# A change to a kernel

A Trainium2 kernel in Tile. Each change is traced through the code before it is run; then its result is given, and at the end why.

## The inputs

From the reference program:

~~~python
D_MODEL = 1024
BATCH = 1
SEQ = 1024
DEPTH = 1
SSM_WIDTH = D_MODEL // 2
SSM_GROUP = 16
SSM_GROUPS = SSM_WIDTH // SSM_GROUP
SSM_STATE = 64
SSM_CHUNK_MAX = 512
DT_MIN = 1e-3
DT_MAX = 1e-1
ATTN_HEADS = 8
HEAD_DIM = 64
ATTN_WIDTH = ATTN_HEADS * HEAD_DIM
IDX_HEADS = 8
IDX_DIM = 64
IDX_SCALE = (IDX_HEADS * IDX_DIM) ** -0.5
TOPK_MAX = 256
Q_BLOCK = 128
RMS_EPS = 1e-6
IN_WIDTHS = (
    SSM_WIDTH,
    SSM_WIDTH,
    ATTN_WIDTH,
    HEAD_DIM,
    HEAD_DIM,
    ATTN_WIDTH,
    IDX_HEADS * IDX_DIM,
    IDX_DIM,
    IDX_HEADS,
    D_MODEL,
    D_MODEL,
)
IN_COLS = sum(IN_WIDTHS)
IN_SPLITS = tuple(int(s) for s in np.cumsum(IN_WIDTHS)[:-1])
D_MIX = 2 * D_MODEL
D_ATT = D_MIX // 2
ATT_HEAD_DIM = 64
ATT_HEADS = D_ATT // ATT_HEAD_DIM
ATT_STEPS = 128
DILATIONS = (1, 4, 16)
D_SSM = D_MIX - D_ATT
SSM_HEAD_DIM = 64
SSM_HEADS = D_SSM // SSM_HEAD_DIM
SSM_GROUPS_2 = 2
SSM_STATE_2 = 128
CONV_WIDTH = 4
CHUNK = 128
NORM_EPS = 1e-5
def setup_inputs(seed=0):
    out = dict(first_inputs(seed))
    for name, value in second_inputs(seed + 1).items():
        if name != "x":
            out[name + "_2"] = value
    return out
def setup_inputs(seed=0):
    import zlib
    import numpy as np
    out = dict(_drawn_inputs(seed))
    spreads = {}
    factors = {'norm_g': 8.0,
     'b_mod': 8.0,
     'a_re': 64.0,
     'a_im': 64.0,
     'b_re': 64.0,
     'b_im': 64.0,
     'c_re': 64.0,
     'c_im': 64.0,
     'log_dt': 64.0,
     'b_glu': 50.274,
     'conv_b_2': 3.46,
     'ln_b_2': 2.676}
    for name, (base, spread) in spreads.items():
        noise = np.random.default_rng([zlib.crc32(name.encode()), seed]).standard_normal(out[name].shape)
        drawn = base * np.exp(spread * noise) if base else spread * noise
        out[name] = __import__('jax').numpy.asarray(drawn.astype(out[name].dtype))
    for name, factor in factors.items():
        out[name] = (out[name] * factor).astype(out[name].dtype)
    return out
~~~

## The kernel

This version passes the check below. Parts that the changes do not touch are left out, as marked.

~~~python
import math
from heapq import heappop, heappush
import numpy as np
import concourse.bass as bass
import concourse.tile as tile
from concourse import mybir
F32 = mybir.dt.float32
F32R = mybir.dt.float32r
I32 = mybir.dt.int32
AF = mybir.ActivationFunctionType
OP = mybir.AluOpType
PSUM = bass.MemoryType.PSUM
# ... lines 13 to 29 left out
    mult = ((d >= 0) & (d <= 128)).astype(np.int64) + ((d >= 0) & (d % 4 == 0) & (d <= 512)) + ((d >= 0) & (d % 16 == 0))
# ... lines 31 to 48 left out
class Sched:
# ... lines 50 to 56 left out
    def spawn(self, gen, prio, *deps):
        t, done = Task(), Ev()
        self.n += 1
        def body():
            for d in deps:
                yield d
            r = yield from gen
            del self.live[t.seq]
            self.fire(done)
            return r
        t.gen, t.prio, t.seq, t.eng, t.name = body(), prio, self.n, None, gen.__name__
        self.live[t.seq] = t
        t.t = self.now()
        self.resume(t, None)
        return done
    def fire(self, ev):
        ev.need -= 1
        ev.last = max(ev.last, self.now())
        if ev.need:
            return
        ev.t = ev.last
        ws, ev.waiting = ev.waiting, []
        for w in ws:
            w.t, w.eng = max(w.t + AFTER[w.eng], ev.t), None
            self.resume(w, None)
    def release(self, slots, item):
        if slots.waiting:
            slots.waiting.sort(key=lambda w: (w.prio, w.seq))
            w = slots.waiting.pop(0)
            w.t, w.eng = max(w.t + AFTER[w.eng], self.now()), None
            self.resume(w, item)
        else:
            self.n += 1
            heappush(slots.free, (self.now(), self.n, item))
# ... lines 91 to 186 left out
def cost_act(name, a, k):
    c = (0.052 if a[1].space == PSUM else 0.095) + size(a[0]) * 0.000833
    for x in ("scale", "bias", "accum_out"):
# ... lines 190 to 223 left out
class Act:
    def __init__(self, hi, lo, kper=None, tper=None):
        self.parts, self.kper, self.tper, self.ready = (hi, lo), kper, tper, None
# ... lines 227 to 241 left out
class Kernel:
# ... lines 243 to 246 left out
    def run(self, upto):
        tc, I, out, dbg, nc = self.tc, self.I, self.out, self.dbg, self.nc
        SC = Sched()
        SC.log = dbg.get("_log")
        P = Port("PE", nc.tensor, cost_pe)
        V = Port("DVE", nc.vector, cost_dve)
        A = Port("Activation", nc.scalar, cost_act)
        G = Port("Pool", nc.gpsimd, cost_pool)
        Q = Port("DMA", nc.sync, cost_dma)
        spawn, fire, release = SC.spawn, SC.fire, SC.release
        guards = []
        cnt = [0]
        def nm(base):
            cnt[0] += 1
            return f"{base}_{cnt[0]}"
        def open_(name, side="left", **kw):
            g = tc.tile_pool(name=name, bufs=1, side=side if "space" not in kw else None, reuse_waits="tile", **kw)
            guards.append((name, g))
            return g.__enter__()
        def close(*names):
            for n in names:
                i = max(j for j, (m, _) in enumerate(guards) if m == n)
                guards.pop(i)[1].__exit__(None, None, None)
        def mark(label):
            if "_marks" in dbg:
                dbg["_marks"].append((int(nc.get_next_instruction_name().split("-")[1]), label))
        def f(ap):
            return ap.bitcast(F32) if ap.dtype == F32R else ap
        def slots(pool, n, shape, dt=F32, tag="s"):
            return Slots([pool.tile(shape, dt, name=nm(tag), tag=nm(tag)) for _ in range(n)])
        def page(pool, shape, dt, tag, bufs):
            return pool.tile(shape, dt, name=nm(tag), tag=tag, bufs=bufs)
        def join(evs):
            for e in evs:
                yield e
        def run_all(gens, prio):
            return [spawn(g, prio) for g in gens]
        pD = open_("D", space=DRAM)
        ps = open_("ps", space=PSUM)
        pC = open_("C")
        pW = open_("W")
        GB = slots(ps, 3, [128, 512], tag="g")
        SB = slots(ps, 2, [128, 512], tag="s")
        TB = slots(ps, 2, [128, 512], tag="t")
        OB = slots(ps, 1, [128, 512], tag="o")
        WS = Slots([tuple(pW.tile([128, 8, 264], F32R, name=nm(x), tag=nm(x)) for x in ("wh", "wl")) for _ in range(2)])
        RAW = slots(pW, 2, [128, 8, 128], tag="raw")
        cst = pC.tile([128, 912], F32, name="cst")
        ident, tri, cm2 = cst[:, 0:128], cst[:, 128:256], cst[:, 256:512]
        selB, ones, negT = cst[:, 512:640], cst[:, 640:768], cst[:, 768:896]
        eye = cst[:, 896:912]
        gs = pC.tile([128, 16], F32, name="gs")
        sc = pC.tile([128, 8], F32, name="sc")
        c1 = pC.tile([128, 128], F32, name="c1")
        wis, rho_c, dtr = c1[:, 0:64].rearrange("p (t h) -> p t h", h=8), c1[:, 64:96], c1.rearrange("p (c h) -> p c h", h=16)
        def dram(name, shape):
            return pD.tile(shape, F32, name=name)
        def mms(psum, lhs_rhs, first=True, last=True, **k):
            n = len(lhs_rhs)
            return [P.matmul(psum, a, b, start=first and i == 0, stop=last and i == n - 1, **k) for i, (a, b) in enumerate(lhs_rhs)]
        def gemm_t(w, m0, m, act, kt, t0, psum):
            hi, lo = w
            for k in range(kt):
                yield act.wait(k, t0)
                yield mms(psum[:m], [(a[:, k, m0:m0 + m], act.get(b, k, t0, 512)) for a, b in ((hi, 0), (hi, 1), (lo, 0))],
                          k == 0, k == kt - 1)
        def gemm_r(w, act, kt, t0, psum, step=1, n=256):
            hi, lo = w
            for k in range(kt):
                yield act.wait(k, t0)
                if step > 1:
                    yield act.wait(k, 512)
                yield mms(psum[:, 0:n], [(act.get(b, k, t0, 128, step), a[:, k, 0:n]) for a, b in ((hi, 0), (hi, 1), (lo, 0))],
                          k == 0, k == kt - 1)
        def tile_t(w, m0, m, act, kt, t0, evac):
            yield act.wait(0, t0)
            b = yield GB
            yield from gemm_t(w, m0, m, act, kt, t0, b)
            yield 1
            yield from evac(b)
            release(GB, b)
        def tile_r(w, act, kt, t0, evac, step=1, n=256):
            yield act.wait(0, t0)
            b = yield GB
            yield from gemm_r(w, act, kt, t0, b, step, n)
            yield 1
            yield from evac(b[:, 0:n])
            release(GB, b)
        def wjob(src, kt, cols, use, lo="G", deps=()):
            return src.rearrange("(k p) n -> p k n", p=128), kt, cols, use, lo, deps
        def wsplit(src, kt, c0, n, raw, box, got, o, eng):
            r = raw[:, 0:kt, 0:n]
            yield Q.dma_start(r, src[:, :, c0:c0 + n])
            yield got
            hi, lo = (x[:, 0:kt, o:o + n] for x in box[0])
            yield A.activation(hi, r, AF.Copy)
            if eng == "G":
                yield G.tensor_tensor(lo, r, f(hi), op=OP.subtract)
            else:
                yield (V.tensor_tensor(lo, r, f(hi), op=OP.subtract), G.tensor_tensor(lo, r, f(hi), op=OP.subtract))
            release(RAW, raw)
        def wuse(slot, w, evs, use, prio):
            yield from join(evs)
            yield from join(run_all(use(w), prio))
            release(WS, slot)
        def wstream(jobs, base):
            for n, (src, kt, cols, use, lo, deps) in enumerate(jobs):
                yield from join(deps)
                prio = base + 10 * n if n > 1 else [1, 2][n]
                yield prio
                if cols is None:
                    raw = yield RAW
                    spawn(use(raw), prio)
                    continue
                evs, o, box, got = [], 0, [], Ev()
                for i, (c0, c) in enumerate(cols):
                    if i == (2 if n >= 40 else 0):
                        box.append((yield WS))
                        fire(got)
                    raw = yield RAW
                    evs.append(spawn(wsplit(src, kt, c0, c, raw, box, got, o, lo), prio))
                    o += c
                if not box:
                    box.append((yield WS))
                    fire(got)
                spawn(wuse(box[0], box[0], evs, use, max(prio, 12)), prio)
        def two(c0):
            return (c0, 128), (c0 + 128, 128)
        def copies(dst, src):
            return A.activation(dst, src, AF.Copy), V.tensor_copy(dst, src)
        def newton_rsqrt(y, yi, t, u):
            yield V.tensor_scalar(yi, u.bitcast(I32), 1, None, op0=OP.logical_shift_right)
            yield V.tensor_scalar(yi, yi, -1.0, float(0x9ef759df), op0=OP.mult, op1=OP.add)
            for _ in range(3):
                if y.shape[1] == 1:
                    yield V.scalar_tensor_tensor(t, y, u, y, op0=OP.mult, op1=OP.mult)
                else:
# ... lines 384 to 386 left out
        def rsqrt(pool, ss, n, mul, eps, tag="n"):
            u, t = (pool.tile([128, n], F32, name=nm("nv"), tag=f"{tag}{j}") for j in range(2))
            yi = pool.tile([128, n], I32, name=nm("ni"))
            yield V.tensor_scalar(u, ss, -0.5 * mul, -0.5 * eps, op0=OP.mult, op1=OP.add)
            y = yi.bitcast(F32)
            yield from newton_rsqrt(y, yi, t, u)
            return y
# ... lines 394 to 396 left out
        X = {}
# ... lines 398 to 406 left out
        def load(dst, src):
            yield Q.dma_start(dst, src)
        def start():
# ... lines 410 to 414 left out
            ss = st.tile([128, 8], F32, name="ss")
            U4 = X["U"].rearrange("c (u g) s p -> u c (g s p)", u=4)
            xt = [st.tile([128, 1024], F32, name=nm("xt")) for _ in range(6)] + [U4[j] for j in range(2)]
            xT = [st.tile([128, 4, 1024], F32, name=nm("xT")) for _ in range(2)]
            junk, vrow = xT[1][:, 0:2, 512:1024], xT[1][0:32, 3, 896:1024]
            wmts = Slots([st.tile([128, 8, 256], F32, name=nm("wmt"), tag=nm("wmt")) for _ in range(2)]
# ... lines 421 to 425 left out
            il = spawn(load(ident, I["cst"][:, 0:128]), -2)
            xl = [spawn(load(xt[t], x[t * 128:(t + 1) * 128]), [-1, -1, -1, -1, 3, 3, 3, 3][t]) for t in range(8)]
            cs = spawn(load(cst[:, 128:912], I["cst"][:, 128:912]), 0)
            xdone = [[Ev() for _ in range(8)] for _ in range(2)]
            def silu_c():
                yield from join(vl)
                yield il
                b = yield TB
                yield P.transpose(b[:, 0:32], vrow, ident[0:32, 0:32])
                yield V.tensor_copy(vcol, b[:, 0:32])
                release(TB, b)
# ... lines 437 to 439 left out
            def square(t):
                yield xl[t]
                yield A.activation(junk, xt[t].rearrange("p (a n) -> p a n", a=2), AF.Square, accum_out=ss[:, t:t + 1])
            def rows(hf, sq):
                yield from join(sq)
                rs = yield from rsqrt(st, ss[:, 4 * hf:4 * hf + 4], 4, 1.0 / D, 1e-6)
# ... lines 446 to 453 left out
            def trans(t, kh):
                bank = (SB, GB)[t % 2] if t < 4 else TB
                b = yield bank
                yield [P.transpose(b[:, k * 128:(k + 1) * 128], xt[t][:, (kh * 4 + k) * 128:(kh * 4 + k + 1) * 128], ident)
# ... lines 458 to 461 left out
            def mod(k, wmt, evs):
                yield from join(evs)
                yield sc_
                bank = yield TB
                b = bank
                yield [P.matmul(b[32 * (q % 4):32 * (q % 4) + 32, 256 * u:256 * u + 256], sc[:, q:q + 1].to_broadcast([128, 32]), wmt[u][:, q, :],
# ... lines 468 to 474 left out
                yield [P.matmul(b[:, j:j + 1], mrow[:, j * 128:(j + 1) * 128], selB[:, 0:1], start=True, stop=True) for j in range(4)]
# ... lines 476 to 479 left out
                release(TB, bank)
# ... lines 481 to 483 left out
            def h_tile(k, hf):
# ... lines 485 to 489 left out
                yield A.activation(h, xk, AF.Identity, bias=sh, scale=sg)
# ... lines 491 to 494 left out
            sq = [spawn(square(t), 1 if t < 4 else 7) for t in range(8)]
            for hf in range(2):
                spawn(rows(hf, sq[4 * hf:4 * hf + 4]), 1)
# ... lines 498 to 508 left out
        def gate_part(j):
            def use(raw):
# ... lines 511 to 514 left out
                b = yield TB
                yield [P.matmul(b[32 * (q % 4):32 * (q % 4) + 32, 0:128], sc[:, q:q + 1].to_broadcast([128, 32]), raw[:, q, :], start=(q < 4),
# ... lines 517 to 521 left out
                release(TB, b)
                yield bl
                b = yield TB
                yield P.matmul(b[0:1, 0:128], selB[:, 0:1], t[:, 0:128], start=True, stop=True)
                yield V.tensor_tensor(t[0:1, 256:384], b[0:1, 0:128], t[0:1, 128:256], op=OP.add)
                release(TB, b)
# ... lines 528 to 530 left out
            return I["w_mod"][0], 8, None, use, "G", ()
# ... lines 532 to 557 left out
        def index_pools():
            yield st_done
            pR, pK = open_("R"), open_("K")
# ... lines 561 to 565 left out
            X["qi"] = [[ix.tile([128, 1024], F32R, name=nm("qi")) for _ in range(2)] for _ in range(2)]
# ... lines 567 to 586 left out
        def wi_rows(hf, w):
            b = yield TB
            yield [P.transpose(b[:, t * 8:(t + 1) * 8], w[0:8, t * 128:(t + 1) * 128], ident[0:8, 0:8]) for t in range(4)]
            release(X["pj"], w)
            yield V.tensor_copy(wis[:, 4 * hf:4 * hf + 4].rearrange("p t h -> p (t h)"), b[:, :32])
            release(TB, b)
# ... lines 593 to 595 left out
        def qi_use(ch):
# ... lines 597 to 606 left out
            def second(w):
                return [tile_t(w, 128 * c2, 128, hT, 8, hf * 512, qi_evac(2 + c2, hf)) for c2 in range(2) for hf in range(2)]
# ... lines 609 to 653 left out
        def xa_use(ch):
            def one(w, c2, hf):
                j = 2 * ch + c2
# ... lines 657 to 664 left out
                yield from tile_t(w, c2 * 128, 128, hT, 8, hf * 512, evac)
            return lambda w: [one(w, c2, hf) for c2 in range(2) for hf in range(2)]
        def kv_use(w):
# ... lines 668 to 674 left out
            def rows(hf, v):
                b = yield TB
                yield [P.transpose(b[:, t * 64:(t + 1) * 64], v[0:64, t * 128:(t + 1) * 128], ident[0:64, 0:64]) for t in range(4)]
                release(X["pj"], v)
                yield A.activation(X["va"][:, 4 * hf:4 * hf + 4].rearrange("p t d -> p (t d)"), b[:, 0:256], AF.Copy)
                release(TB, b)
# ... lines 681 to 685 left out
        def q_use(ch):
# ... lines 687 to 690 left out
            def one(w, c2, hf):
                c = 2 * ch + c2
# ... lines 693 to 699 left out
                yield from tile_t(w, c2 * 128, 128, hT, 8, hf * 512, evac)
            return lambda w: [one(w, c2, hf) for c2 in range(2) for hf in range(2)]
        def gates(dst, evs, ch, silu):
            def one(w, c2, hf):
                k = 2 * ch + c2
# ... lines 705 to 714 left out
                yield from tile_t(w, c2 * 128, 128, hT, 8, hf * 512, evac)
            return lambda w: [one(w, c2, hf) for c2 in range(2) for hf in range(2)]
# ... lines 717 to 720 left out
        def exp_acc(pool, x, n, p=None):
            xc, k, r, ki = (pool.tile([128, n], I32 if j == 3 else F32, name=nm("ex"), tag=f"ex{j}") for j in range(4))
            if p is None:
                p = pool.tile([128, n], F32, name=nm("exp"))
# ... lines 725 to 738 left out
        def s5_pre():
            yield ix_open
            sp = open_("sp", "right")
            def col(n, tag=None):
                return sp.tile([128, n], F32, name=nm("sc"), tag=tag or nm("sc"))
# ... lines 744 to 746 left out
            ls.append(spawn(load(ldt, I["log_dt"].to_broadcast([128, 32])), 5))
            yield from join(ls)
            b = yield TB
            yield [P.transpose(b[:, d * 32:(d + 1) * 32], stg[:, d, :], ident[0:32, 0:32]) for d in range(2)]
            aa = col(64)
            yield V.tensor_copy(aa, b[:, :64])
            release(TB, b)
# ... lines 754 to 762 left out
            c2 = float(np.float32(round((2 * math.pi - c1) * 2 ** 20) / 2 ** 20))
            c3 = 2 * math.pi - c1 - c2
            yield V.scalar_tensor_tensor(r, t1, -c1, ph, op0=OP.mult, op1=OP.add)
            yield V.scalar_tensor_tensor(r, t1, -c2, r, op0=OP.mult, op1=OP.add)
# ... lines 767 to 779 left out
            for m in (1, 2, 4):
                yr, yi = (pw[:, d, m, None, :].to_broadcast([128, m, 32]) for d in (0, 1))
# ... lines 782 to 812 left out
            lo = sp.tile([128, 2, 16, 32], F32, name="lo")
# ... lines 814 to 826 left out
            for tb, n in ((lo, 16), (hi, 8)):
# ... lines 828 to 830 left out
                while m < n:
                    yr, yi = (un[:, d, None, :].to_broadcast([128, m, 32]) for d in (0, 1))
# ... lines 833 to 859 left out
            yield tt(G, dsk, eye[:, None, :].to_broadcast([128, 8, 16]), dcol[:, :, None].to_broadcast([128, 8, 16]), OP.mult)
            outs = []
            def store(dst, src):
                outs.append(spawn(load(dst, src), 6))
                return outs[-1]
            for q in range(8):
                gq = slice(4 * q, 4 * q + 4)
                if q % 4 == 0:
                    br = sp.tile([128, 2, 16, 16], F32, name=nm("br"), tag="br")
                    v = [I[n][0][4 * q:4 * q + 16].rearrange("g n p -> n g p") for n in ("b_re", "b_im")]
                    ls = [spawn(load(br[h:h + 64, d], v[s]), 5) for h, d, s in ((0, 0, 0), (64, 0, 1), (0, 1, 1), (64, 1, 0))]
                if q % 2 == 0:
                    cc = sp.tile([128, 2, 2, 64], F32, name=nm("cc"), tag="cc")
                    cr8, ci8 = (I[n][0][4 * q:4 * q + 8].rearrange("g p n -> (g p) n") for n in ("c_re", "c_im"))
                    lc = [spawn(load(cc[:, d, u], src), 5) for d, u, src in ((0, 0, cr8), (0, 1, ci8), (1, 0, ci8), (1, 1, cr8))]
                tab = [sp.tile([128, 4, 8, 16], F32, name=nm("tab"), tag=f"tab{j}") for j in range(2)]
                wk9 = sp.tile([128, 4, 9, 16], F32, name=nm("wk"), tag="wk")
                wk = wk9[:, :, 0:8]
                hv = [hi[:, d, :, gq].rearrange("p a g -> p g a")[:, :, :, None].to_broadcast([128, 4, 8, 16]) for d in (0, 1)]
                lv = [lo[:, d, :, gq].rearrange("p a g -> p g a")[:, :, None, :].to_broadcast([128, 4, 8, 16]) for d in (0, 1)]
# ... lines 880 to 887 left out
                if q % 4 == 0:
# ... lines 889 to 891 left out
                    b4 = sp.tile([128, 2, 16, 16], F32, name=nm("bb"), tag="bb")
                    w = sp.tile([128, 16, 16], F32, name=nm("bw"), tag="bw")
                    crb = cr[:, gh][:, :, None].to_broadcast([128, 16, 16])
                    cib = ci[:, gh][:, :, None].to_broadcast([128, 16, 16])
# ... lines 896 to 902 left out
                mbt = sp.tile([128, 4, 8, 16], F32, name=nm("mbt"), tag="mbt")
                pv = [pd[:, d, :, gq].rearrange("p t g -> p g t")[:, :, :, None].to_broadcast([128, 4, 8, 16]) for d in (0, 1)]
                bv = [bb[:, d][:, :, None, :].to_broadcast([128, 4, 8, 16]) for d in (0, 1)]
# ... lines 906 to 908 left out
                def flip(q, mbt):
                    yield 1.5
                    b = yield TB
                    yield [P.transpose(b[:, g * 128:(g + 1) * 128], mbt[:, g].rearrange("p s c -> p (s c)"), ident) for g in range(4)]
                    mbx = sp.tile([128, 4, 192], F32, name=nm("mbx"), tag="mbx")
# ... lines 914 to 916 left out
                    release(TB, b)
                    spawn(fire_after([store(mb_d[q], mbx)], mb_ev[q]), 6)
                fl = spawn(flip(q, mbt), 7)
                if q % 2 == 0:
# ... lines 921 to 924 left out
                    b = yield TB
                    yield [P.transpose(b[:, d * 128:(d + 1) * 128], cc[:, d].rearrange("p u n -> p (u n)"), ident) for d in range(2)]
                    ct = sp.tile([128, 2, 8, 16], F32, name=nm("ct"), tag="ct")
                    yield A.activation(ct.rearrange("p d g c -> p (d g c)"), b[:, 0:256], AF.Copy)
                    release(TB, b)
                ov = sp.tile([128, 4, 9, 16], F32, name=nm("ov"), tag="ov")
                pv = [pw[:, d, 0:9, gq].rearrange("p t g -> p g t")[:, :, :, None].to_broadcast([128, 4, 9, 16]) for d in (0, 1)]
                cv = [ct[:, d, 4 * (q % 2):4 * (q % 2) + 4][:, :, None, :].to_broadcast([128, 4, 9, 16]) for d in (0, 1)]
# ... lines 933 to 940 left out
                b = yield TB
                yield [P.matmul(b[32 * g:32 * g + 16, 0:128], bb[:, 0, g, :], ov[:, g, 0:8, :].rearrange("p t c -> p (t c)"),
                                start=True, stop=True, tile_position=(0, 32 * g), share=0.02 if g else 0.214) for g in range(4)]
                yield [A.activation(kd[32 * g:32 * g + 16, 112:240], b[32 * g:32 * g + 16, 0:128], AF.Copy) for g in range(4)]
                release(TB, b)
# ... lines 946 to 953 left out
        def topk():
# ... lines 955 to 959 left out
            T, fb, fs = (tk.tile([128, 6], I32, name=nm("tk")) for _ in range(3))
            cn, zt = (tk.tile([128, 6], F32, name=nm("tk")) for _ in range(2))
# ... lines 962 to 988 left out
            for i in range(2, 8):
# ... lines 990 to 993 left out
                yield V.tensor_tensor_scan(jk[:, :n], ones[:, 0:1].to_broadcast([128, n]), eq[:, :n], 0.0, OP.mult, OP.add)
# ... lines 995 to 1000 left out
        def want(slot, parts, prio, *deps):
            box, ev = [], Ev()
            def fetch():
                yield from join(deps)
# ... lines 1005 to 1045 left out
        def s5_stream(s, s5p, ys, uts, mbs, tabs, ovs, toeps, slots_, q_done, toep_done):
            utS, mbS, tabS, ovS = slots_
            m1, m2, h1 = (s5p.tile([128, 512], F32, name=nm("s5m")) for _ in range(3))
            h = [t.rearrange("p (g c) -> p g c", g=4) for t in (m1, h1)]
            yield G.memset(h[1][:, :, 0:1], 0.0)
            for gb in range(4):
# ... lines 1052 to 1060 left out
                yield [P.matmul(o[:, g * 128:(g + 1) * 128], mbx[:, g, c:c + 128], ut[:, g], start=True, stop=True)
# ... lines 1062 to 1070 left out
                yield [V.tensor_tensor_scan(m2[:, g * 128:(g + 1) * 128], rho_c[:, 4 * q + g:4 * q + g + 1].to_broadcast([128, 128]),
# ... lines 1072 to 1091 left out
        def gelu(gb, box, ysS, gqS, done):
# ... lines 1093 to 1095 left out
            for t4 in range(2):
# ... lines 1097 to 1103 left out
                b = yield TB
                yield [P.transpose(b[:, t * 128:(t + 1) * 128], yv[:, t, :], ident) for t in range(4)]
# ... lines 1106 to 1108 left out
                release(TB, b)
# ... lines 1110 to 1119 left out
        def weights(sm, st, i, q, kh, kl, table, scale):
# ... lines 1121 to 1132 left out
            def flip(j0, w):
                b = yield TB
                sl = slice(j0 * 128, (j0 + w) * 128)
                yield [P.transpose(b[:, j * 128:(j + 1) * 128], sm[:, (j0 + j) * 128:(j0 + j + 1) * 128], ident) for j in range(w)]
                yield copies(sm[:, sl], b[:, :w * 128])
                release(TB, b)
            yield from join([spawn(piece(o), prio) for o in range(0, n, 512)])
            yield A.activation(sm[:, :n], sm[:, :n], AF.Exp, scale=-1.0, bias=st[:, 0:1], accum_out=st[:, 1:2])
# ... lines 1141 to 1143 left out
        def row_slots(pool):
            return Slots([[pool.tile([128, 1152], F32, name=nm("sm"), tag=nm("sm")) for _ in range(2)] + [pool.tile([128, 16], F32, name=nm("st"), tag=nm("st"))]
                          for _ in range(2)])
        def duo(S_, prio, parts, v):
# ... lines 1148 to 1155 left out
            yield [P.matmul(ob[64 * e:64 * e + 64, 128 * u:128 * u + 128], v(e, j), at[u][e][:, j * 128:(j + 1) * 128], start=(j == 0),
# ... lines 1157 to 1165 left out
        def dsa():
# ... lines 1167 to 1171 left out
            qS = Slots([da.tile([128, 1024], F32R, name=nm("qa"), tag=nm("qa")) for _ in range(4)])
# ... lines 1173 to 1236 left out
        def ya_load(k, t4, y0, y1):
# ... lines 1238 to 1240 left out
            src = t.rearrange("p (t c) -> p t c", t=4)
            o0, o1 = (y[:, k, :].rearrange("p (c t) -> p t c", t=8)[:, 4 * t4:4 * t4 + 4] for y in (y0, y1))
            yield A.activation(o0, src, AF.Copy)
            yield V.tensor_tensor(o1, src, f(o0), op=OP.subtract)
            release(X["gz"], t)
            fire(X["yact"].ready[k])
        def glu_use(k):
            def one(w, hf):
# ... lines 1249 to 1259 left out
                def gate(b):
                    yield A.activation(b, b, AF.Tanh, scale=0.5, bias=bgl[:, 4 + k:5 + k])
# ... lines 1262 to 1271 left out
        def ao_use(ch):
            def one(w, c2, hf):
                k = 2 * ch + c2
# ... lines 1275 to 1285 left out
                yield from tile_t(w, c2 * 128, 128, X["gact"], 4, hf * 512, evac)
            return lambda w: [one(w, c2, hf) for c2 in range(2) for hf in range(2)]
        def merge_pools():
# ... lines 1289 to 1291 left out
            close("da", "K", "R")
# ... lines 1293 to 1297 left out
            act = X["bact"] = Act(*[[pb.tile([128, 1, 1024], F32R, name=nm("yb"), tag=nm("yb")) for _ in range(3)] for _ in range(2)], kper=1)
# ... lines 1299 to 1321 left out
        def bo_use(ch):
            def one(w, c2, hf):
                k = 2 * ch + c2
# ... lines 1325 to 1331 left out
                yield from tile_t(w, c2 * 128, 128, X["bact"], 4, hf * 512, evac)
# ... lines 1333 to 1339 left out
            return lambda w: [one(w, c2, hf) for hf in range(2) for c2 in range(2)]
# ... lines 1341 to 1344 left out
        def x1_pools():
# ... lines 1346 to 1351 left out
            ss = xp.tile([128, 8], F32, name="ssx")
            jk = xp.tile([128, 1024], F32, name="jx")
            X["x1"] = [xp.tile([128, 1024], F32, name=nm("x1")) for _ in range(8)]
            X["tm"] = slots(xp, 3, [128, 256], tag="tm")
            X["gb"] = gb
            X["gbl"] = spawn(load(gb, gate_d.to_broadcast([128, 1024])), 20, gate_ev)
# ... lines 1358 to 1361 left out
            yield from join([spawn(x1_half(hf, xp, ss, jk, fg), 30 + hf) for hf in range(2)])
# ... lines 1363 to 1367 left out
        def x1_half(hf, xp, ss, jk, fg):
            def square(t):
                yield x1_ev[t]
                yield A.activation(jk, X["x1"][t], AF.Square, accum_out=ss[:, t:t + 1])
            def cols(k):
                b = yield TB
                yield [P.transpose(b[:, t * 128:(t + 1) * 128], X["x1"][4 * hf + t][:, k * 128:(k + 1) * 128], ident) for t in range(4)]
# ... lines 1375 to 1377 left out
                release(TB, b)
# ... lines 1379 to 1389 left out
            rs = yield from rsqrt(xp, ss[:, 4 * hf:4 * hf + 4], 4, 1.0 / D, 1e-6, "x")
            st = []
            yield from join([spawn(row(t, rs[:, t % 4:t % 4 + 1], st), 29) for t in ts])
            yield from join([spawn(cols(k), 30 + k) for k in range(8)])
# ... lines 1394 to 1419 left out
        rstd, rstd_ev, sq_last = {}, [Ev(), Ev()], [None, None]
# ... lines 1421 to 1426 left out
        def silu_use(dst, evs, ch):
            def one(w, c2, hf):
                k = 2 * ch + c2
                yield zp_open
                t = yield X["zp"]
                def evac(b):
                    yield A.activation(t, b, AF.Tanh, scale=0.5)
                    yield V.scalar_tensor_tensor(t, t, 1.0, b, op0=OP.add, op1=OP.mult)
                    spawn(store(), 2)
                def store():
                    yield Q.dma_start(dst[k * 128:(k + 1) * 128, hf * 512:hf * 512 + 512], t)
                    release(X["zp"], t)
                    fire(evs[k])
                    if evs is zt_ev:
                        fire(last_ev[hf])
                yield from tile_t(w, c2 * 128, 128, xact, 8, hf * 512, evac)
            return lambda w: [one(w, c2, hf) for hf in ((1, 0) if evs is zt_ev else (0, 1)) for c2 in range(2)]
        dt_ev, last_ev = Ev(16), [Ev(16 + 8 + 16), Ev(16 + 8 + 16)]
        def v_use(ch):
            def one(w, t):
                z = yield X["zp"]
                def evac(b):
                    yield copies(z[:, 0:256], b[:, 0:256])
                    if ch < 2:
                        yield V.tensor_copy(dtr[:, t, 8 * ch:8 * ch + 8], b[:, 256:264])
                        fire(dt_ev)
                    spawn(store(), 2)
                def store():
                    yield Q.dma_start(v_d[t * 128:(t + 1) * 128, ch * 256:ch * 256 + 256], z[:, 0:256])
                    release(X["zp"], z)
                    fire(v_ev[ch])
                    fire(last_ev[t // 4])
                yield from tile_r(w, xact, 8, t * 128, evac, n=264 if ch < 2 else 256)
            return lambda w: [one(w, t) for t in range(8)]
        def gate_mix(u, half, k, done):
            r = half * 1024 + k * 128
            yield Q.dma_start(mix_d[r:r + 128], u)
            fire(mix_ev[half][k])
            sq, prev, mine = X["sq"], sq_last[half], Ev()
            sq_last[half] = mine
            if prev is None:
                yield A.activation(sq, u, AF.Square)
            else:
                yield A.activation(u, u, AF.Square)
                yield prev
                yield (G.tensor_tensor(sq, sq, u, op=OP.add), V.tensor_tensor(sq, sq, u, op=OP.add))
            fire(mine)
            fire(done)
            count_mix[half] += 1
            if count_mix[half] == 8:
                b = yield TB
                yield [P.matmul(b[:, t:t + 1], sq[:, t * 128:(t + 1) * 128], ones[:, 0:1], start=True, stop=True) for t in range(8)]
                ss = X["c2"].tile([128, 8], F32, name=nm("ssm"))
                yield V.tensor_copy(ss, b[:, 0:8])
                release(TB, b)
                rstd[half] = yield from rsqrt(X["c2"], ss, 8, 1.0 / 1024, 1e-5, "m")
                fire(rstd_ev[half])
        count_mix = [0, 0]
        ssd_ev, acs_ev = Ev(), Ev()
        def ssd_pools():
            yield x1_closed
            mark("ssd")
            X["c2"] = open_("C2")
            X["sq"] = X["c2"].tile([128, 1024], F32, name="sq")
            X["cn2"] = X["c2"].tile([128, 16], F32, name="cn2")
            sd = open_("sd")
            X["sd"] = sd
            X["ac"] = slots(sd, 1, [128, 1024], tag="ac")
            for n, shape in (("dt", [128, 8, 16]), ("nacs", [128, 128]), ("dec", [128, 128]), ("eend", [128, 128]),
                             ("cw", [128, 12, 5]), ("dsk2", [128, 8]), ("BT", [128, 1024]), ("CT", [128, 1024]), ("Br", [128, 8, 128])):
                X[n] = sd.tile(shape, F32, name=n, tag=n)
            X["xs"] = slots(sd, 4, [128, 1024], tag="xs")
            for n, k, shape in (("xg", 2, [128, 8, 64]), ("R", 2, [128, 8, 128]), ("E", 2, [128, 8, 128]), ("xd", 1, [128, 8, 64]),
                                ("pv", 2, [128, 8, 64]), ("zl", 2, [128, 512])):
                X[n] = slots(sd, k, shape, tag=n)
            X["raw"] = slots(sd, 2, [128, 1028], tag="cr")
            for _, _, r in X["raw"].free:
                yield G.memset(r[:, 0:4], 0.0)
            ls = [spawn(load(X["cw"][:, :, k], I["conv_w_2"][0][k].rearrange("(c p) -> p c", p=128)), 20) for k in range(4)]
            ls.append(spawn(load(X["cw"][:, :, 4], I["conv_b_2"][0].rearrange("(c p) -> p c", p=128)), 20))
            ds = [spawn(load(X["dsk2"][64 * e:64 * e + 64], I["d_skip_2"][0].rearrange("(c e) -> e c", e=2)[e:e + 1].to_broadcast([64, 8])), 21)
                  for e in range(2)]
            ds += [spawn(load(X["cn2"][:, 8 * j:8 * j + 8], I[n][0].rearrange("(k p) -> p k", p=128)), 21)
                   for j, n in enumerate(("att_norm_g_2", "ssm_norm_g_2"))]
            yield from join(ls)
            yield V.tensor_scalar(X["cw"], X["cw"], 0.5, None, op0=OP.mult)
            yield from join(ds)
            fire(sd_open)
        def ssd_prep():
            yield dt_ev
            yield sd_open
            sd, dt = X["sd"], X["dt"]
            col = lambda n: sd.tile([128, 128], F32, name=nm(n), tag=n)
            dtb = sd.tile([128, 2, 16], F32, name="dtb")
            yield from join([spawn(load(dtb[:, j], I[n].to_broadcast([128, 16])), 20) for j, n in enumerate(("dt_bias_2", "a_log_2"))])
            yield V.tensor_tensor(dt, dtr, dtb[:, 0, None, :].to_broadcast([128, 8, 16]), op=OP.add)
            dt2 = dt.rearrange("p c h -> p (c h)")
            e1, e2, e3 = col("e1"), col("e2"), col("e3")
            yield V.tensor_scalar(e1, dt2, -1.0, None, op0=OP.mult)
            yield V.tensor_tensor(e1, dt2, e1, op=OP.min)
            e1 = yield from exp_acc(sd, e1, 128)
            yield V.tensor_scalar(e2, e1, 2.0, None, op0=OP.add)
            yield V.reciprocal(e2, e2)
            yield V.tensor_tensor(e1, e1, e2, op=OP.mult)
            yield V.tensor_tensor(e2, e1, e1, op=OP.mult)
# ... lines 1532 to 1538 left out
            adt = sd.tile([128, 8, 16], F32, name=nm("adt"), tag="e1")
            yield V.scalar_tensor_tensor(adt, dt, -1.0, an[:, None, :].to_broadcast([128, 8, 16]), op0=OP.mult, op1=OP.mult)
            adt2 = adt.rearrange("p c h -> p (c h)")
            b = yield TB
            yield [P.matmul(b[:, 0:128], tri, adt2, start=True, stop=True), P.matmul(b[:, 128:256], ones, adt2, start=True, stop=True),
                   P.matmul(b[:, 256:384], adt2, tri, start=True, stop=True)]
# ... lines 1545 to 1547 left out
            yield V.tensor_scalar(X["nacs"], b[:, 0:128], -1.0, None, op0=OP.mult)
            yield V.tensor_tensor(X["dec"], b[:, 128:256], X["nacs"], op=OP.add)
            yield A.activation(X["dec"], X["dec"], AF.Exp)
            yield A.activation(X["eend"], b[:, 128:256], AF.Exp)
            release(TB, b)
# ... lines 1553 to 1556 left out
        def conv(w, m0, ct, dst, done, prio, deps=()):
# ... lines 1558 to 1562 left out
            spawn(conv_tail(r, ct, dst, done), 40, *deps)
# ... lines 1564 to 1587 left out
        def xs_use(g, ch):
            def go(w):
                prio = SC.cur.prio
                return [conv(w, 128 * c2, 4 * g + 2 * ch + c2, xs_t[g][2 * ch + c2], xs_ev[g][2 * ch + c2], prio) for c2 in range(2)]
            return go
        def ssd_core(g):
            yield bc_ev[g]
            BT, CT, Br = X["BT"], X["CT"], X["Br"]
            for t4 in range(2):
                b = yield TB
                yield [P.transpose(b[:, t * 128:(t + 1) * 128], BT[:, (4 * t4 + t) * 128:(4 * t4 + t + 1) * 128], ident) for t in range(4)]
                yield copies(Br[:, 4 * t4:4 * t4 + 4].rearrange("p t n -> p (t n)"), b)
                release(TB, b)
            yield from join(xs_ev[g])
            yield ssd_ev
            yield acs_ev
            xs = [x[0] for x in xs_t[g]]
            prev = {-1: None}
            pv_ev = [Ev() for _ in range(8)]
            ends = []
            for c in range(8):
                ends.append(spawn(chunk(g, c, xs, prev, pv_ev), 30 + c))
            yield from join(ends)
            fire(core_done[g])
            gd = [spawn(gate_ssm(g, k, xs[k]), 50 + k) for k in range(4)]
            yield from join(gd)
            if g:
                close("sd")
                fire(sd_closed)
        def gate_ssm(g, k, u):
            kk = 4 * g + k
            yield zs_ev[kk]
            for hf in range(2):
                z = yield X["zl"]
                sl = slice(hf * 512, hf * 512 + 512)
                yield Q.dma_start(z, zs_d[kk * 128:(kk + 1) * 128, sl])
                yield V.scalar_tensor_tensor(u[:, sl], z, 0.5, u[:, sl], op0=OP.mult, op1=OP.mult)
                release(X["zl"], z)
            d = Ev()
            yield from gate_mix(u, 1, kk, d)
            release(X["xs"], u)
        def chunk(g, c, xs, prev, pv_ev):
            BT, CT, Br = X["BT"], X["CT"], X["Br"]
            cs = slice(c * 128, (c + 1) * 128)
            hs = slice(c * 16 + 8 * g, c * 16 + 8 * g + 8)
            dt2 = X["dt"].rearrange("p c h -> p (c h)")
            xg_ev, e_ev, r_ev = Ev(), Ev(), Ev()
            T = {}
            def bc(ap, n=64):
                return ap[:, :, None].to_broadcast([128, 8, n])
            def rows():
                T["xg"] = yield X["xg"]
                b = yield TB
                yield [P.transpose(b[:, k * 128:(k + 1) * 128], xs[k][:, cs], ident) for k in range(4)]
                yield V.tensor_tensor(T["xg"], b.rearrange("p (h d) -> p h d", h=8), bc(dt2[:, hs]), op=OP.mult)
                release(TB, b)
                fire(xg_ev)
            def decay():
                R = yield X["R"]
                E = yield X["E"]
                T["R"], T["E"] = R, E
                yield Q.dma_start(R, acs_d[hs].rearrange("(o h) l -> o h l", o=1).to_broadcast([128, 8, 128]))
                yield [V.scalar_tensor_tensor(E[:, h], R[:, h], X["nacs"][:, c * 16 + 8 * g + h:c * 16 + 8 * g + h + 1], negT, op0=OP.add, op1=OP.add)
                       for h in range(8)]
                spawn(off(R), 50 + c)
                yield A.activation(E, E, AF.Exp)
                b = yield TB
                yield P.matmul(b[:, 0:128], BT[:, cs], CT[:, cs], start=True, stop=True)
                yield V.tensor_tensor(E, E, b[:, None, 0:128].to_broadcast([128, 8, 128]), op=OP.mult)
                release(TB, b)
                fire(e_ev)
            def off(R):
                if c:
                    yield A.activation(R, R, AF.Exp)
                    yield G.tensor_tensor(R, R, CT[:, None, cs].to_broadcast([128, 8, 128]), op=OP.mult)
                fire(r_ev)
            def state():
                yield xg_ev
                xd = yield X["xd"]
                yield G.tensor_tensor(xd, T["xg"], bc(X["dec"][:, hs]), op=OP.mult)
                if c:
                    yield pv_ev[c - 1]
                nx = yield X["pv"]
                if c:
                    yield G.tensor_tensor(nx, prev[c - 1], bc(X["eend"][:, hs]), op=OP.mult)
                b = yield SB
                sb = b
                yield P.matmul(sb, Br[:, c], xd.rearrange("p h d -> p (h d)"), start=True, stop=True)
                release(X["xd"], xd)
                s3 = sb.rearrange("p (h d) -> p h d", h=8)
                if c:
                    yield V.tensor_tensor(nx, nx, s3, op=OP.add)
                else:
                    yield V.tensor_copy(nx, s3)
                release(SB, b)
                prev[c] = nx
                fire(pv_ev[c])
            spawn(rows(), 50 + c)
            spawn(decay(), 1300 + c)
            if c < 7:
                spawn(state(), 1200 + c)
            yield xg_ev
            yield e_ev
            yield r_ev
            if c:
                yield pv_ev[c - 1]
            yb = yield OB
            xg, E, R, pv = T["xg"], T["E"], T["R"], prev[c - 1]
            ops = []
            for k in range(4):
                for a, bb in ((xg, E), (pv, R))[:2 if c else 1]:
                    for e in range(2):
                        ops.append(P.matmul(yb[64 * e:64 * e + 64, k * 128:(k + 1) * 128], a[:, 2 * k + e], bb[:, 2 * k + e], start=(a is xg),
                                            stop=(a is pv or c == 0), tile_position=(0, 64 * e), skip_group_check=True,
                                            share=0.054 if e else 0.215))
            yield ops
            release(X["R"], R)
            release(X["E"], E)
# ... lines 1706 to 1716 left out
        def att_pools():
# ... lines 1718 to 1720 left out
            X["half"] = Slots([at.tile([128, 512], F32R, name=nm("hf"), tag=nm("hf")) for _ in range(20)])
# ... lines 1722 to 1726 left out
        def kq_use(hp):
            def keys(w, hf, prio):
                yield at_open
                t = []
                for _ in range(4):
                    t.append((yield X["half"]))
# ... lines 1733 to 1738 left out
            def queries(w, hf, prio):
                yield at_open
                t = []
                for _ in range(2):
                    t.append((yield X["half"]))
# ... lines 1744 to 1786 left out
        def att_free(hp, us, tabs, vv, boxes):
            H = kq[hp]
            yield from join(us)
            for hf in (1, 0):
                for n in ("kh", "kl", "q"):
                    for t in H[hf][n]:
                        release(X["half"], t)
# ... lines 1794 to 1804 left out
        def mix_half(half, act, free, hf):
# ... lines 1806 to 1808 left out
            for k in range(8):
                spawn(mix_tile(half, act, k, hf), 1300 + 8 * hf + k)
        def mix_tile(half, act, k, hf):
            yield mix_ev[half][k]
            S_ = X["ms"] if half == 0 else X["zp"]
            t = yield S_
            r = half * 1024 + k * 128
            yield Q.dma_start(t, mix_d[r:r + 128, hf * 512:hf * 512 + 512])
            g = X["cn2"][:, 8 * half + k:8 * half + k + 1]
# ... lines 1818 to 1822 left out
        def ssm_use(ch):
            def one(w, t):
# ... lines 1825 to 1828 left out
                def evac(b):
                    if t >= 4:
                        fire(ssm_free)
                    yield rstd_ev[1]
                    yield A.activation(o[:, 0:256], b, AF.Copy, scale=rstd[1][:, t:t + 1])
# ... lines 1834 to 1840 left out
        def final_pools():
            yield from join([att_done, rstd_ev[0]])
# ... lines 1843 to 1847 left out
            for n, src in (("fg", I["final_g"]), ("lg", I["ln_g_2"][0]), ("lb", I["ln_b_2"][0])):
                rows[n] = fp.tile([128, 1024], F32, name=n)
                ls.append(spawn(load(rows[n], src.rearrange("(o n) -> o n", o=1).to_broadcast([128, 1024])), 60))
            X["rows"] = rows
            X["acc"] = [fp.tile([128, 1024], F32, name=nm("acc")) for _ in range(8)]
            X["pp"] = slots(fp, 2, [128, 1024], tag="pp")
            X["fst"] = [fp.tile([128, 8], F32, name=nm("fs")) for _ in range(8)]
# ... lines 1855 to 1859 left out
            X["pg2"] = [fp.tile([128, 8, 512], F32R, name=nm("m2")) for _ in range(2)]
# ... lines 1861 to 1874 left out
        def final_use(ch):
            def one(w, t, prio):
                if ch >= 2:
                    yield prio
                def evac(b):
# ... lines 1880 to 1883 left out
                    yield V.scalar_tensor_tensor(a, b, rstd[0][:, t:t + 1], a, op0=OP.mult, op1=OP.add)
# ... lines 1885 to 1909 left out
        P_ = {"i": [wjob(w_in, 8, [(2688, 72)], ki_use)] + [wjob(w_in, 8, two(2176 + 256 * j), qi_use(j)) for j in range(2)],
              "u": [wjob(w_in, 8, two(256 * ch), xa_use(ch)) for ch in range(2)],
              "w": [wjob(w_in, 8, [(1536, 128)], kv_use)],
              "q": [wjob(w_in, 8, two(1024 + 256 * ch), q_use(ch)) for ch in range(2)],
              "l": [wjob(w_in, 8, two(512 + 256 * ch), gates(za_d, za_ev, ch, True)) for ch in range(2)],
              "r": [wjob(w_in, 8, two(1664 + 256 * ch), gates(zb_d, zb_ev, ch, True)) for ch in range(2)],
              "c": [wjob(w_in, 8, two(2760 + 256 * ch), gates(ga_d, ga_ev, ch, False)) for ch in range(4)],
              "d": [wjob(w_in, 8, two(3784 + 256 * ch), gates(gb_d, gb_ev, ch, False)) for ch in range(4)],
              "g": [gate_part(ch) for ch in range(8)]}
        jobs = [P_[o[0]][int(o[1])] for o in "i0 i1 i2 g5 q0 r0 g6 u1 w0 d0 c2 l1 g1 r1 c3 g0 l0 u0 g2 d1 g4 c1 q1 c0 g7 d2 g3 d3".split()]
        jobs += [wjob(wg, 4, [(128 * k, 128), (512 + 128 * k, 128)], glu_use(k)) for k in range(4)]
        jobs += [wjob(wa, 4, two(256 * ch), ao_use(ch)) for ch in range(4)]
        jobs += [wjob(wb, 4, two(256 * ch), bo_use(ch)) for ch in range(4)]
        jobs += [wjob(wo, 8, two(256 * ch), wout_use(ch)) for ch in range(4)]
        T_ = {"z": [wjob(w2, 8, two(4096 + 256 * ch), silu_use(zs_d, zs_ev, ch)) for ch in range(4)],
              "b": [wjob(w2, 8, [(6144 + 128 * g, 128), (6400 + 128 * g, 128)], bc_use(g)) for g in range(2)],
              "x": [wjob(w2, 8, two(5120 + 512 * g + 256 * ch), xs_use(g, ch)) for g in range(2) for ch in range(2)],
              "v": [wjob(w2, 8, [*two(2048 + 256 * ch)] + [(6656 + 8 * ch, 8)] * (ch < 2), v_use(ch)) for ch in range(4)],
              "t": [wjob(w2, 8, two(3072 + 256 * ch), silu_use(zt_d, zt_ev, ch)) for ch in range(4)],
              "k": [wjob(w2, 8, [(128 * hp, 128), (1024 + 128 * hp, 128)], kq_use(hp)) for hp in range(8)]}
        jobs += [T_[o[0]][int(o[1])] for o in "z1 v1 x1 b0 v0 x0 b1 z0 t0 x2 x3 z3 z2 t2 t1 k0 k1 v2 k2 k3 v3 k4 k5 k6 t3 k7".split()]
        jobs += [wjob(wo2[1024:2048], 8, two(256 * ch), ssm_use(ch)) for ch in range(4)]
        jobs += [wjob(wo2[0:1024], 8, two(256 * ch), final_use(ch)) for ch in range(4)]
# ... lines 1933 to 1954 left out
        for n, src in (("ya", ya_d), ("ybg", yb_d), ("q", q_d), ("za", za_d), ("zb", zb_d), ("ga", ga_d), ("gb", gb_d), ("x2", xh_d),
                       ("ssg", mix_d[1024:2048]), ("attg", mix_d[0:1024]), ("gate", gate_d)):
            if n in dbg:
                nc.sync.dma_start(dbg[n], src)
# ... lines 1959 to 1964 left out
def kernel(**inputs):
# ... lines 1966 to 1972 left out
    cst, tab = consts()
    for name, a in [(n, _np.ascontiguousarray(inputs[n])) for n in _INS] + [("cst", cst), ("tab", tab)]:
# ... lines 1975 to 1985 left out
~~~

## The check

Each version is built for the chip and then run in the instruction-level simulator with its race detector on. The run must end, and the outputs must be finite and agree with the reference within bounds. A version can fail by a data race, a semaphore race, a deadlock, NaN or inf, wrong values, a read of memory that it has not written, or a refusal by the build. The simulator fills memory that was never written with NaN and refuses most reads of bytes that still belong to an earlier tile. Tile gives a tile its slot at its first write; tiles of one tag take their slots in the order in which the code first writes them, while other ready work may be reordered; a deadlock over slots is found when the kernel is built.

## Change 1, to the kernel above

~~~diff
--- before.py
+++ after.py
@@ -293,7 +293,7 @@
         RAW = slots(pW, 2, [128, 8, 128], tag="raw")
         cst = pC.tile([128, 912], F32, name="cst")
         ident, tri, cm2 = cst[:, 0:128], cst[:, 128:256], cst[:, 256:512]
-        selB, ones, negT = cst[:, 512:640], cst[:, 640:768], cst[:, 768:896]
+        selB, ones = cst[:, 512:640], cst[:, 640:768]
         eye = cst[:, 896:912]
         gs = pC.tile([128, 16], F32, name="gs")
         sc = pC.tile([128, 8], F32, name="sc")
@@ -1647,13 +1647,14 @@
                 E = yield X["E"]
                 T["R"], T["E"] = R, E
                 yield Q.dma_start(R, acs_d[hs].rearrange("(o h) l -> o h l", o=1).to_broadcast([128, 8, 128]))
-                yield [V.scalar_tensor_tensor(E[:, h], R[:, h], X["nacs"][:, c * 16 + 8 * g + h:c * 16 + 8 * g + h + 1], negT, op0=OP.add, op1=OP.add)
-                       for h in range(8)]
-                spawn(off(R), 50 + c)
-                yield A.activation(E, E, AF.Exp)
                 b = yield TB
                 yield P.matmul(b[:, 0:128], BT[:, cs], CT[:, cs], start=True, stop=True)
-                yield V.tensor_tensor(E, E, b[:, None, 0:128].to_broadcast([128, 8, 128]), op=OP.mult)
+                cb = b[:, 128:256]
+                yield V.tensor_tensor(cb, b[:, 0:128], tri, op=OP.mult)
+                for h in range(8):
+                    yield A.activation(E[:, h], R[:, h], AF.Exp, bias=X["nacs"][:, c * 16 + 8 * g + h:c * 16 + 8 * g + h + 1])
+                spawn(off(R), 50 + c)
+                yield V.scalar_tensor_tensor(E, E, 1.0, cb[:, None, :].to_broadcast([128, 8, 128]), op0=OP.min, op1=OP.mult)
                 release(TB, b)
                 fire(e_ev)
             def off(R):
~~~

### Trace

1. The diff, hunk by hunk.
 - Hunk 1 drops the name `negT` for `cst[:, 768:896]`; `selB` and `ones` keep their columns, and `eye` stays at 896.
 - Hunk 2, in `decay()`: eight DVE ops writing E with `negT`, and one Exp over the whole of E, go away. The matmul into `b[:, 0:128]` of a TB bank moves up. New: `cb = b[:, 128:256]`, a DVE product of `b[:, 0:128]` and `tri` into `cb`, eight ACT Exp ops `E[:, h]` from `R[:, h]` with bias from `nacs`, and one DVE op `min(E,1)*cb` into E. `spawn(off(R))` moves after the eight Exp ops.

2. Is `negT` used elsewhere? The printed lines show it only in `decay()`. Columns 768:896 are still loaded by `load(cst[:, 128:912], ...)`. Uses in omitted lines cannot be checked; an unresolved name would stop the build. Its form (name, tri-like mask added before exp) fits this use alone.

3. Mathematics. Old: E[s,h,l] = exp(R[l] + nacs[s] + negT[s,l]) times CB[s,l]. R holds acs rows broadcast over partitions; nacs is minus acs per partition s. `tri` is the lhsT of `P.matmul(b[:, 0:128], tri, adt2, ...)`, giving out[m] = sum over k of tri[k,m]*adt[k], a cumulative sum, so tri[k,m] = 1 for k <= m. As a mask on [s,l], tri is 1 for s <= l. The product CB: `BT[:, cs]` stationary gives rows s, `CT[:, cs]` gives columns l. So the mask keeps s <= l, which is causal and agrees with a negT that removes s > l.

4. Without negT, does exp overflow for s > l? adt is `dt * -1 * an`, and acs falls along l when adt is negative. For s > l, acs[l]-acs[s] is positive and equals the sum of dt*exp(a_log) over l+1..s. Overflow needs more than about 88. With Exp = +Inf, `min(Inf, 1.0)` = 1, then times cb = 0 gives 0. The result would be finite. But is Inf "on the way" something the check rejects? The stated failures include NaN or inf, with outputs required finite; an intermediate Inf in E written by ACT could be flagged. Its size: dt is a softplus of projected value plus `dt_bias_2`, a = exp(`a_log_2`). Factors in `setup_inputs` list neither. Typical Mamba draws have dt in 1e-3..1e-1 and A in 1..16; dt of 0.1 with A 16 over 127 steps gives 203, above 88. With the projection added, dt can be larger still. So Inf in E is plausible, yet the next op clamps it before any product.

5. For s <= l the argument is non-positive up to rounding, so exp <= 1 to rounding; the min changes only rounding residue. On the diagonal, R and nacs come from two matmuls with different operand order, so the difference can be tiny and positive; the clamp is harmless.

6. Operands. `V.tensor_tensor(cb, b[:, 0:128], tri)`: one PSUM input, one SBUF input, fp32 PSUM output. The Trainium skill's PSUM page allows at most one PSUM tensor input for VectorE and 4-byte writes. The last op has E in SBUF and cb in PSUM: one PSUM input. The bias is a [128,1] SBUF pointer, and `E[:, h]`, `R[:, h]` are [128,128]. The broadcast middle dimension matches the old one.

7. Bank hazards. The bank is [128,512] fp32, 2 KiB; columns 128:256 are inside. Matmul writes, DVE reads and writes cb, DVE reads it later: Tile tracks each dependency. The bank is held across eight Exp ops until `release(TB, b)`. Does this hold block progress? While holding TB, decay waits for no slot: R and E were taken before. `off(R)` takes none. TB has two slots; no cycle appears.

8. Is R overwritten early? `off` does in-place Exp on R and must follow the eight reads. It is spawned after the eight `yield`s, and all are on ACT with Tile's WAR edges. `r_ev` still gates the release of R. For c = 0, off merely fires `r_ev`. At c = 7, hs = 112+8g, so nacs columns end at 127: in range.

9. Does E hold its previous tenant? Release of E follows the `ops` matmuls; new writers carry the WAR edge. Every E[:, h], h 0..7, is written before the last op reads all of E.

10. Does the cost model accept the new calls? `cost_act` covers `bias`; size and space are read from APs. `cost_dve` is left out, but the same op kinds with PSUM outputs (`V.tensor_tensor` into b) do not occur in the printed lines; plain PSUM outputs do for ACT.

11. Weighing. The mask, clamp, slots and operands close. The riskiest new access is the unmasked Exp for s > l, closed by `op0=OP.min` with 1.0 before multiplying by cb's zero. What remains is whether an intermediate Inf arises and is refused. The forecast is a pass, with E as the rival.

Verdict before the run: it passes the check (chance of passing: 68 in 100).

### Result

The version produced NaN or inf.

~~~text
NonfiniteError: dt.float32@R_291_7878_set+640:[[1024, 128], [1, 128]]_acted has 121 nonfinite elements, 0.738525390625%
~~~

## Why change 1 failed

Another version passed the same check. Against the failing version (the hunks that bear on the fault; 2 others are left out):

~~~diff
--- before.py
+++ after.py
@@ -293,7 +293,7 @@
         RAW = slots(pW, 2, [128, 8, 128], tag="raw")
         cst = pC.tile([128, 912], F32, name="cst")
         ident, tri, cm2 = cst[:, 0:128], cst[:, 128:256], cst[:, 256:512]
-        selB, ones = cst[:, 512:640], cst[:, 640:768]
+        selB, ones, negT = cst[:, 512:640], cst[:, 640:768], cst[:, 768:896]
         eye = cst[:, 896:912]
         gs = pC.tile([128, 16], F32, name="gs")
         sc = pC.tile([128, 8], F32, name="sc")
@@ -1647,14 +1649,13 @@
                 E = yield X["E"]
                 T["R"], T["E"] = R, E
                 yield Q.dma_start(R, acs_d[hs].rearrange("(o h) l -> o h l", o=1).to_broadcast([128, 8, 128]))
+                yield [V.scalar_tensor_tensor(E[:, h], R[:, h], X["nacs"][:, c * 16 + 8 * g + h:c * 16 + 8 * g + h + 1], negT, op0=OP.add, op1=OP.add)
+                       for h in range(8)]
+                spawn(off(R), 50 + c)
+                yield A.activation(E, E, AF.Exp)
                 b = yield TB
                 yield P.matmul(b[:, 0:128], BT[:, cs], CT[:, cs], start=True, stop=True)
-                cb = b[:, 128:256]
-                yield V.tensor_tensor(cb, b[:, 0:128], tri, op=OP.mult)
-                for h in range(8):
-                    yield A.activation(E[:, h], R[:, h], AF.Exp, bias=X["nacs"][:, c * 16 + 8 * g + h:c * 16 + 8 * g + h + 1])
-                spawn(off(R), 50 + c)
-                yield V.scalar_tensor_tensor(E, E, 1.0, cb[:, None, :].to_broadcast([128, 8, 128]), op0=OP.min, op1=OP.mult)
+                yield V.tensor_tensor(E, E, b[:, None, 0:128].to_broadcast([128, 8, 128]), op=OP.mult)
                 release(TB, b)
                 fire(e_ev)
             def off(R):
~~~

The message names a 128 by 128 view of R at offset 640, which is 5 times 128: the shape and offset of the input of `A.activation(E[:, h], R[:, h], AF.Exp, bias=X["nacs"]...)` at h = 5. 121 of 16384 elements is the printed 0.738525 percent. The in-place Exp in `off` covers all of R, so it does not fit that shape.

The argument is acs[l] minus acs[s]. `adt` is built with a factor -1.0, so acs falls along l, and for s > l the argument is positive, growing with s - l. Above about 88.7 an fp32 exp is inf. The count is close to a corner triangle of 15 by 16 over 2, that is 120, which suggests that only the longest lags overflow.

The clamp `op0=OP.min` and the product with the zeros in `cb` come in a later instruction. The check lists NaN or inf as a failure, and the message is raised on the result of an activation, not on an output, so the run stops at the Exp.

The two hunks shown restore `negT`, added before Exp, so masked arguments never grow. This cures the overflow; `negT`'s value is not printed.

By arithmetic min(inf, 1) is 1 and times 0 is 0, and an overflowed finite argument gives no NaN, so by that arithmetic the product would still be finite; what a chip would give was not run.

The trace in hindsight. Step 4 reached the very place: "Inf in E is plausible, yet the next op clamps it before any product." It asked whether an intermediate inf is rejected and never answered. The check's list names "NaN or inf" without limiting it to the outputs, and the message shows that an intermediate result counts. Step 11 then closed the access by `op0=OP.min` and in the next sentence left the question open, yet forecast a pass.

The size was also argued from typical Mamba draws, which the page does not print. What the code did show is that `negT` had been the only bound on the s > l half before Exp, that a chunk spans 128 steps, and that a mean of about 0.7 per step is enough for overflow.

The closings in steps 3, 5, 6 and 9 stand: the causal mask, the rounding on the diagonal, one PSUM input per VectorE op, and E fully written. The trace named no second fault.

To carry over. When a mask added before an Exp is replaced by a clamp or a zero product after it, bound the Exp's argument over the masked half as well, because this check rejects an inf in the intermediate even where later arithmetic would remove it.
